# A change to a kernel

A Trainium2 kernel in raw Bass. Each change is traced through the code before it is run; then its result is given, and at the end why.

## The inputs

From the reference program:

~~~python
D_MODEL = 1024
BATCH = 1
SEQ = 128
DEPTH = 4
DEC_BATCH = 1
DEC_SEQ = 1024
PAST_LEN = 128
GRID_W = 64
N_MIXERS = 3
D_INNER = D_MODEL
RMS_EPS = 1e-6
RWKV_HEAD = 64
RWKV_HEADS = D_INNER // RWKV_HEAD
DECAY_LORA = 64
ICL_LORA = 64
GN_EPS = 64e-5
HEAD_DIM = 64
N_HEADS = D_INNER // HEAD_DIM
KV_HEADS = 4
Q_PER_KV = N_HEADS // KV_HEADS
ROPE_FREQS = HEAD_DIM // 4
ROPE_BASE = 10000.0
Q_BLOCK = 128
ATTN_IN_COLS = (N_HEADS + 2 * KV_HEADS) * HEAD_DIM + D_INNER
CONV_W = 3
N_LAYERS_A = (DEPTH + 2) // 3
N_LAYERS_B = (DEPTH + 1) // 3
N_LAYERS_C = DEPTH // 3
kernel_name = 'hybrid_rwkv7_gqa_shortconv_diffusion_step'
~~~

The reference program's inputs, by name, type and shape:

~~~text
x_prompt: float32 [1, 128, 1024]
x_sample: float32 [1, 1024, 1024]
state_rwkv: float32 [1, 2, 2, 16, 64, 64]
cache_k: float32 [1, 1, 128, 4, 64]
cache_v: float32 [1, 1, 128, 4, 64]
c: float32 [1, 1024]
c_ctx: float32 [1024]
norm_pre: float32 [4, 1024]
norm_post: float32 [4, 1024]
w_ada: float32 [4, 1024, 3072]
b_ada: float32 [4, 3072]
rwkv_mu: float32 [2, 6, 1024]
rwkv_w_in: float32 [2, 4, 1024, 1024]
rwkv_decay0: float32 [2, 2, 1024]
rwkv_decay1: float32 [2, 2, 1024, 64]
rwkv_decay2: float32 [2, 2, 64, 1024]
rwkv_icl0: float32 [2, 2, 1024]
rwkv_icl1: float32 [2, 2, 1024, 64]
rwkv_icl2: float32 [2, 2, 64, 1024]
rwkv_k_k: float32 [2, 1024]
rwkv_k_a: float32 [2, 1024]
rwkv_r_k: float32 [2, 16, 64]
rwkv_gn_w: float32 [2, 1024]
rwkv_gn_b: float32 [2, 1024]
rwkv_w_out: float32 [2, 1024, 1024]
attn_w_in: float32 [1, 1024, 2560]
attn_q_norm: float32 [1, 64]
attn_k_norm: float32 [1, 64]
attn_w_out: float32 [1, 1024, 1024]
conv_w_in: float32 [1, 1024, 4096]
conv_w: float32 [1, 3, 1024]
conv_b: float32 [1, 1024]
conv_w_out: float32 [1, 1024, 1024]
~~~

## The kernel

This version passes the check below. Parts that the changes do not touch are left out, as marked.

~~~python
from contextlib import ExitStack
import math
import numpy as np
import concourse.bass as bass
from concourse import mybir
from concourse.alu_op_type import AluOpType as ALU
ACT = mybir.ActivationFunctionType
F32 = mybir.dt.float32
P = 128
D = 1024
NB = D // P
CTX = 128
LAT = 1024
T = CTX + LAT
NT = T // P
NLT = LAT // P
CH = 3
CW = T // CH
HD = 64
# ... lines 20 to 29 left out
def build(nc, io, layers=(0, 1, 2, 3)):
# ... lines 31 to 33 left out
    g.scan_in = dram("scan_in", (NT * NB, 9, P, P))
    g.scan_y = dram("scan_y", (NT * NB, P, 2, P))
    g.state = dram("state_chain", ((NT + 1) * NB, P, 2, HD))
    ctx = ExitStack()
    with ctx:
# ... lines 39 to 44 left out
        g.ident = sb("ident", [P, P])
# ... lines 46 to 51 left out
        g.ps = ctx.enter_context(nc.psum_tensor("ps", [P, 8, 512], F32))
# ... lines 53 to 85 left out
def slot_view(ps_banks):
    return ps_banks[:, :, 0:CW]
def as3(ap):
    return ap.rearrange("p (c n) -> p c n", c=CH)
# ... lines 90 to 102 left out
def phase_start(nc, g):
    io = g.io
    c = chan_layout()
    with ExitStack() as ctx:
# ... lines 107 to 113 left out
        rows = g.arena[0:2, at:at + 3072]
# ... lines 115 to 120 left out
        def _(sp):
            sp.dma_start(cond, io["cond"]).then_inc(cond_ok, 16)
            sp.dma_start(g.ident[:, :], io["ident"]).then_inc(ident_in, 16)
# ... lines 124 to 133 left out
        def _(act):
            act.wait_ge(cond_ok, 16)
            nc.scalar.activation(sig, cond, ACT.Sigmoid).then_inc(sig_ok, 1)
            for layer in range(4):
                for q in range(6):
# ... lines 139 to 141 left out
                    nc.scalar.copy(rows[:, q * 512:(q + 1) * 512], g.ps[0:2, q % 2, :]).then_inc(rows_sb, 1)
        @block.tensor
        def _(pe):
            pe.wait_ge(silu_ok, 1)
            pe.wait_ge(ident_in, 16)
            for layer in range(4):
# ... lines 148 to 158 left out
                for b in range(24):
                    mm = pe.transpose(g.ps[:, 2, 2 * b:2 * b + 2], rows[:, b * P:(b + 1) * P], g.ident[0:2, 0:2])
# ... lines 161 to 187 left out
def norm_matmuls(pe, g, sq, sq_ok, used, banks):
    for b in range(NB):
        pe.wait_ge(sq_ok, b + 1)
        for c in range(CH):
            mm = pe.matmul(g.ps[:, banks + c, 0:CW], g.ones[:, :], sq[b % 2][:, c * CW:(c + 1) * CW],
                           start=b == 0, stop=b == NB - 1)
        mm.then_inc(used, 1)
def phase_prenorm(nc, g, layer):
# ... lines 196 to 200 left out
    with ExitStack() as ctx:
# ... lines 202 to 224 left out
        def _(dve):
            dve.wait_ge(sq_used, NB)
            nc.vector.tensor_scalar(as3(ms), slot_view(g.ps[:, 0:3, :]), 1.0 / D, RMS_EPS, ALU.mult, ALU.add).then_inc(ms_ok, 1)
# ... lines 228 to 251 left out
def multiply(pe, g, rhs, slot, bank, done):
    for k in range(NB):
        for c in range(CH):
            mm = pe.matmul(g.ps[:, bank + c, 0:CW], g.slab[:, slot, k * P:(k + 1) * P], rhs[:, k, c * CW:(c + 1) * CW],
                           start=k == 0, stop=k == NB - 1)
    mm.then_inc(done, 1)
def project(pe, g, rhs, count, n0, slab_in, evacuated, proj_done):
    def one(n, u):
        s = (n0 + u) % WSLOTS
        bank = 3 * ((n0 + u) % 2)
        pe.wait_ge(slab_in[s], 16 * (n // WSLOTS + 1) if isinstance(n, int) else (n - s) * (16 // WSLOTS) + 16)
        if not isinstance(n, int) or n >= 2:
# ... lines 264 to 290 left out
def phase_rwkv_project(nc, g, layer, j):
# ... lines 292 to 294 left out
    with ExitStack() as ctx:
# ... lines 296 to 313 left out
        def _(act):
            for m in range(4):
                arr = (A_R, A_K, A_V, A_G)[m]
                for b in range(NB):
# ... lines 318 to 322 left out
                    nc.scalar.copy(as3(st), slot_view(g.ps[:, 3 * (n % 2):3 * (n % 2) + 3, :])).then_inc(evacuated, 1)
# ... lines 324 to 327 left out
            for m in (4, 5):
# ... lines 329 to 331 left out
                nc.scalar.activation(as3(lora[m - 4]), slot_view(g.ps[:, 3 * (n % 2):3 * (n % 2) + 3, :]), fn).then_inc(evacuated, 1)
# ... lines 333 to 354 left out
def phase_rwkv_lora(nc, g, j):
# ... lines 356 to 362 left out
    with ExitStack() as ctx:
# ... lines 364 to 390 left out
        def _(pe):
            pe.wait_ge(up_in, 16)
            def rates(b):
                for z in range(2):
                    for w in range(2):
# ... lines 396 to 398 left out
                        for c in range(CH):
                            mm = pe.matmul(g.ps[:, c, 0:CW], up[:, (w * 2 + z) * NB + b, :], lora[w][:, c * CW:(c + 1) * CW],
                                           start=True, stop=True)
                        mm.then_inc(up_mm, 1)
            for b in range(NB):
# ... lines 404 to 407 left out
                for c in range(CH):
                    mm = pe.matmul(g.ps[:, 3 + c, 0:CW], g.head_ones[:, :], sq[b % 2][:, c * CW:(c + 1) * CW], start=True, stop=True)
                mm.then_inc(norm_mm, 1)
        @block.scalar
        def _(act):
            for b in range(NB):
                for z in range(2):
                    for w in range(2):
# ... lines 416 to 421 left out
                        nc.scalar.activation(as3(st), slot_view(g.ps[:, 0:3, :]), ACT.Sigmoid, bias=bias).then_inc(up_sb, 1)
# ... lines 423 to 435 left out
        def _(dve):
# ... lines 437 to 446 left out
            for b in range(NB):
# ... lines 448 to 452 left out
                nc.vector.tensor_scalar(as3(root[b % 2]), slot_view(g.ps[:, 3:6, :]), 1e-24, None, ALU.max).then_inc(clamp_ok, 1)
                dve.wait_ge(inv_ok, b + 1)
                nc.vector.tensor_tensor(inv[b % 2], inv[b % 2], kc[b % 2], op=ALU.mult).then_inc(kk_ok, 1)
PAIRS = NT * NB // 2
CTX_PAIRS = NB // 2
MASKS = {name: i for i, name in enumerate(("strict", "incl", "lv0t", "lv1", "lv2", "lv3", "lv4", "lv5", "eye"))}
def phase_scan(nc, g, j):
# ... lines 460 to 482 left out
    hn = take(4, HD)
# ... lines 484 to 496 left out
    bk_rhs, bk_sa = [[bk[:, t] for t in range(2)] for bk in (bk_rhs, bk_sa)]
    b_st = g.ps[:, 6, 0:256].rearrange("p (a n) -> p a n", a=4)
    rows = [slice(0, HD), slice(HD, P)]
    cols = rows
    V = nc.vector
    with ExitStack() as ctx:
        sem = Sems(nc, ctx)
        const_in, init_in, scan_ok, d1_ok, d0_ok, exp_ok, fac_ok, t_ok, kd_ok, b_ok, w_ok, wp_ok = sem(
            "const_in", "init_in", "scan_ok", "d1_ok", "d0_ok", "exp_ok", "fac_ok", "t_ok", "kd_ok", "b_ok", "w_ok", "wp_ok")
# ... lines 506 to 521 left out
        known = lambda q: isinstance(q, int)
        @block.sync
        def _(sp):
# ... lines 525 to 527 left out
            def load_raw(q, p, i):
                for s in range(2):
                    n = 2 * q + s
                    back = (NB - 1 - n) if known(q) and q < CTX_PAIRS else ((NT + 1) * NB - 1) - n
# ... lines 532 to 554 left out
        def _(pe):
            U4 = range(4)
            def chain_rhs(c, p):
# ... lines 558 to 560 left out
                for u in U4:
                    pe.matmul(b_rhs[:, u, :], wA[p][:, u, :], hs[:, u, :], start=True, stop=False)
                    for z in range(2):
                        for h in range(2):
                            mm = pe.matmul(b_rhs[rows[z], u, cols[h]], tak_t[p][h][:, u, cols[z]], tokV[p][:, u, cols[h]],
                                           start=False, stop=h == 1)
                mm.then_inc(rhs_mm, 1)
            def chain_sa(c, p):
                pe.wait_ge(rhs_ok, c + 1)
                for u in U4:
                    for h in range(2):
                        for z in range(2):
                            mm = pe.matmul(b_sa[rows[z], u, cols[h]], inv_t[p][h][:, u, cols[z]], rhs_sb[:, u, cols[h]],
                                           start=True, stop=True)
                mm.then_inc(sa_mm, 1)
            def chain_state(c, p):
                pe.wait_ge(sa_ok, c + 1)
                for u in U4:
                    for h in range(2):
                        pe.matmul(b_st[rows[h], u, :], tokB[p][:, u, cols[h]], sa_sb[:, u, cols[h]], start=True, stop=False)
                        mm = pe.matmul(b_st[rows[h], u, :], tokK[p][:, u, cols[h]], tokV[p][:, u, cols[h]], start=False, stop=True)
                mm.then_inc(st_mm, 1)
            def chain_y(c, p):
                for u in U4:
                    pe.matmul(b_sa[:, u, :], hs[:, u, :], wR[p][:, u, :], start=True, stop=False)
                    for h in range(2):
                        out = b_sa[rows[h], u, :]
# ... lines 588 to 590 left out
            def tok_head(bk, p, h):
                for t, src in enumerate((wB, wK)):
                    for u in U4:
                        mm = pe.transpose(bk[t][:, u, :], src[p][h][rows[h], u, :], g.ident[rows[h], cols[h]])
                mm.then_inc(tok_mm, 1)
            def pair(q, p, i):
# ... lines 597 to 609 left out
                for h in range(2):
                    pe.wait_ge(eye_ok, 2 * q + h + 1)
                    for u in U4:
                        mm = pe.transpose(b_x[h][:, u, :], XT[h][:, u, :], g.ident[:, :])
# ... lines 614 to 616 left out
                for k in range(1, LEVELS - 1):
                    for h in range(2):
# ... lines 619 to 629 left out
                        if k > 1:
                            for u in U4:
                                mm = pe.transpose(b_xt[h][:, u, :], X[h][:, u, :], g.ident[:, :])
# ... lines 633 to 637 left out
                    if k == 4:
                        if chain:
                            pe.wait_ge(hn_ok, 2 * q)
                        for u in U4:
                            mm = pe.transpose(b_rhs[:, u, :], raw[p][:, R_V, u, :], g.ident[:, :])
# ... lines 643 to 652 left out
                for h in range(2):
                    pe.wait_ge(xa_ok, 10 * q + 8 + h + 1)
                    for u in U4:
                        d = u % 2
                        mm = pe.matmul(b_u[h][rows[1 - d], u, 0:HD], tab_t[h][:, u, cols[1 - d]], X[h][:, u, cols[d]], start=True, stop=True)
# ... lines 658 to 660 left out
                    for u in U4:
                        mm = pe.transpose(b_xt[h][:, u, :], X[h][:, u, :], g.ident[:, :])
                    mm.then_inc(t_mm, 1)
                tok_head(bk_rhs, p, 1)
                for h in range(2):
                    pe.wait_ge(u6_ok, 4 * q + 2 * h + 2)
                    pe.wait_ge(xt_ok, 10 * q + 8 + h + 1)
                    for u in U4:
                        d = u % 2
                        mm = pe.matmul(b_x[h][rows[d], u, 0:HD], U[h][:, u, 0:HD], inv_t[p][h][:, u, cols[1 - d]], start=True, stop=True)
# ... lines 671 to 693 left out
        def _(act):
            A = nc.scalar
            def chain_rhs(c):
                act.wait_ge(rhs_mm, c + 1)
                A.copy(rhs_sb, b_rhs).then_inc(rhs_ok, 1)
            def chain_sa(c):
                act.wait_ge(sa_mm, c + 1)
                A.copy(sa_sb, b_sa).then_inc(sa_ok, 1)
# ... lines 702 to 706 left out
            def chain_y(c, p, i):
                act.wait_ge(y_mm, c + 1)
                act.wait_ge(y_stored[p], 16 * i)
                A.copy(ystage[p], b_sa).then_inc(y_ok, 1)
# ... lines 711 to 714 left out
            def exps(q, which=range(6)):
# ... lines 716 to 720 left out
                for e in which:
                    d, out, src, sign = todo[e]
                    A.activation(sd(out)[:, :, d, :], sd(src)[:, :, d, :], ACT.Exp, scale=sign).then_inc(exp_ok, 1)
            def factors(q, p):
                s_ = -DECAY_SCALE
                for d, out, src, col in ((0, f_in[p], cum, HD - 1), (1, f_out[p], cum, HD - 1), (0, f_out[p], d1, P - 1), (1, f_in[p], d1, P - 1)):
                    A.activation(out.rearrange("p (s d) -> p s d", s=2)[:, :, d], sd(src)[:, :, d, col], ACT.Exp, scale=s_).then_inc(fac_ok, 1)
            def tok(q, t, bk, dst):
                act.wait_ge(tok_mm, 3 * q + t + 1)
                A.copy(dst, bk).then_inc(tok_ok, 1)
            def tok_head(q, h, bk, p):
                act.wait_ge(tok_mm, 3 * q + h + 2)
                A.copy(tokB[p][:, :, cols[h]], bk[0])
                A.copy(tokK[p][:, :, cols[h]], bk[1]).then_inc(tok_ok, 1)
            exps(0)
            factors(0, 0)
            def pair(q, p, i):
# ... lines 738 to 743 left out
                for h in range(2):
                    act.wait_ge(x1_mm, 2 * q + h + 1)
                    A.copy(X[h], b_x[h]).then_inc(x1_ok, 1)
                if chain:
                    chain_sa(c)
                for k in range(2, LEVELS):
                    for h in range(2):
                        act.wait_ge(t_mm, 10 * q + 2 * (k - 2) + h + 1)
                        if k == LEVELS - 1:
                            for d in range(2):
                                A.copy(sd(U[h])[rows[1 - d], :, d, 0:HD], sd(b_u[h])[rows[1 - d], :, d, 0:HD]).then_inc(u6_ok, 1)
                        A.copy(XT[h] if k < LEVELS - 1 else inv_t[p][h], b_xt[h]).then_inc(xt_ok, 1)
# ... lines 756 to 771 left out
                for h in range(2):
                    act.wait_ge(f_mm, 2 * q + h + 1)
                    act.wait_ge(xt_ok, 10 * q + 8 + h + 1)
                    for d in range(2):
                        A.copy(sd(inv_t[p][h])[rows[d], :, d, cols[1 - d]], sd(b_x[h])[rows[d], :, d, 0:HD]).then_inc(inv_ok, 1)
# ... lines 777 to 786 left out
        def _(dve):
            def prep_decay(q, p, i):
                dve.wait_ge(raw_in[p], 112 * i + 112)
                dve.wait_ge(exp_ok, 6 * q)
# ... lines 791 to 794 left out
                V.tensor_tensor(d1, cum, cum[:, :, HD - 1:HD].to_broadcast([P, 4, P]), op=ALU.subtract).then_inc(d1_ok, 1)
# ... lines 796 to 803 left out
            def prep_ab(q, p):
                V.tensor_tensor(bb, raw[p][:, R_KK], raw[p][:, R_A], op=ALU.mult).then_inc(b_ok, 1)
                dve.wait_ge(exp_ok, 6 * q + 6)
                V.scalar_tensor_tensor(wA[p], raw[p][:, R_KK], -1.0, eA, op0=ALU.mult, op1=ALU.mult).then_inc(w_ok, 1)
                dve.wait_ge(b_ok, q + 1)
                for h in range(2):
                    V.tensor_tensor(wB[p][h][rows[h]], bb[rows[h]], eB[rows[h]], op=ALU.mult).then_inc(w_ok, 1)
            def wide(f, h):
                return f[rows[h]].rearrange("p (a n) -> p a n", n=1).to_broadcast([HD, 4, HD])
            def start_state(c, p, i, ctx_pair):
# ... lines 814 to 817 left out
                for h in range(2):
                    if ctx_pair:
                        V.memset(hs[rows[h], :, cols[h]], 0.0).then_inc(hs_ok, 1)
                    else:
                        V.tensor_tensor(hs[rows[h], :, cols[h]], hin[p][rows[h]], wide(f_in[p], h), op=ALU.mult).then_inc(hs_ok, 1)
            def new_state(c, p, i):
# ... lines 824 to 826 left out
                for h in range(2):
                    V.tensor_tensor(hn[rows[h]], b_st[rows[h]], hs[rows[h], :, cols[h]], op=ALU.add).then_inc(hn_ok, 1)
                dve.wait_ge(hn_ok, 2 * c + 2)
                dve.wait_ge(h_stored[p], 16 * i)
                V.tensor_tensor(hout[p], hn, f_out[p].rearrange("p (a n) -> p a n", n=1).to_broadcast([P, 4, HD]), op=ALU.mult).then_inc(ho_ok, 1)
            def pair(q, p, i):
# ... lines 833 to 864 left out
                for t, (bk, dst, m) in enumerate(((b_u, tak_t, "strict"), (b_xt, trb_t, "incl"), (b_x, trk_t, "incl"))):
                    for h in range(2):
                        dve.wait_ge(late_mm, 6 * q + 2 * t + h + 1)
                        V.tensor_tensor(sd(dst[p][h]), sd(bk[h]), mask(m), op=ALU.mult).then_inc(late_ok, 1)
# ... lines 869 to 880 left out
        def _(pool):
            def prep(q, p):
                pool.wait_ge(kd_ok, q + 1)
                pool.wait_ge(exp_ok, 6 * q + 6)
                if not known(q) or q >= 2:
                    pool.wait_ge(y_mm, q - 1)
                for h in range(2):
                    nc.gpsimd.tensor_tensor(wK[p][h][rows[h]], kd[rows[h]], eB[rows[h]], op=ALU.mult).then_inc(wp_ok, 1)
# ... lines 889 to 899 left out
def phase_rwkv_finish(nc, g, j):
# ... lines 901 to 908 left out
    V, A = nc.vector, nc.scalar
    with ExitStack() as ctx:
        sem = Sems(nc, ctx)
        y_ok, mean_mm, yc_ok, sq_ok, var_mm, root_ok, inv_ok, yn_ok, ya_ok, as_ok, t_ok, kd_ok, p_ok, bonus_mm, bonus_ok, y2_ok, sig_ok, silu_ok, out_ok = sem(
            "y_ok", "mean_mm", "yc_ok", "sq_ok", "var_mm", "root_ok", "inv_ok", "yn_ok", "ya_ok", "as_ok", "t_ok", "kd_ok", "p_ok", "bonus_mm",
# ... lines 914 to 917 left out
        def _(sp):
            for b in range(NB):
# ... lines 920 to 924 left out
                for i in range(1, NT):
                    sp.dma_start(dst(YB)[:, i], g.scan_y[NB * (NT - i) + NB - 1 - b, :, 1]).then_inc(in_[b % 2], 16)
# ... lines 927 to 929 left out
        def _(pe):
            def heads(src, banks, done):
                for c in range(CH):
                    mm = pe.matmul(g.ps[:, banks + c, 0:CW] if banks < 6 else g.ps[:, 6, 0:CW], g.head_ones[:, :],
                                   src[:, c * CW:(c + 1) * CW], start=True, stop=True)
                mm.then_inc(done, 1)
            for b in range(NB):
# ... lines 937 to 940 left out
                pe.wait_ge(p_ok, b + 1)
# ... lines 942 to 947 left out
        def _(act):
            for b in range(NB):
# ... lines 950 to 953 left out
                A.activation(sig, load[b % 2][:, GG, :], ACT.Sigmoid).then_inc(sig_ok, 1)
# ... lines 955 to 957 left out
                A.activation(sq, yy, ACT.Square).then_inc(sq_ok, 1)
# ... lines 959 to 961 left out
                A.activation(as3(root), slot_view(g.ps[:, 0:3, :]), ACT.Ln, bias=g.eps[:, 0:1], scale=1.0 / HD).then_inc(root_ok, 1)
                act.wait_ge(root_ok, b + 1)
                A.activation(root, root, ACT.Exp, scale=-0.5).then_inc(inv_ok, 1)
        @block.vector
        def _(dve):
            for b in range(NB):
# ... lines 968 to 977 left out
                V.scalar_tensor_tensor(p[b % 2], asum[b % 2], ch(g, "r_k", 8 * j + b), ld[:, RR, :], op0=ALU.mult, op1=ALU.mult).then_inc(p_ok, 1)
                dve.wait_ge(mean_mm, b + 1)
                V.scalar_tensor_tensor(as3(yy), slot_view(g.ps[:, 0:3, :]), -1.0 / HD, as3(yy), op0=ALU.mult, op1=ALU.add).then_inc(yc_ok, 1)
# ... lines 981 to 983 left out
                V.tensor_tensor(as3(bonus), slot_view(g.ps[:, 3:6, :]), as3(ld[:, VV, :]), op=ALU.mult).then_inc(bonus_ok, 1)
# ... lines 985 to 997 left out
        def _(pool):
            for b in range(NB):
                ld = load[b % 2]
                pool.wait_ge(in_[b % 2], 256 * (b // 2 + 1))
                if b >= 2:
                    pool.wait_ge(p_ok, b - 1)
# ... lines 1004 to 1006 left out
def attn_memory(g):
    rest = g.big[3].rearrange("p b t -> p (b t)")
    keys = rest[:, 0:2560].rearrange("p (b t) -> p b t", b=2)
    vals = rest[:, 2560:5120].rearrange("p (t n) -> p t n", n=256)
# ... lines 1011 to 1013 left out
    return keys, vals, wv, cos, sin
def phase_attention_project(nc, g):
    h, q, sg = g.big[0], g.big[1], g.big[2]
    keys, vals, wv, cos, sin = attn_memory(g)
# ... lines 1018 to 1020 left out
    V, A = nc.vector, nc.scalar
    QK = NB + 2
    with ExitStack() as ctx:
# ... lines 1024 to 1032 left out
        def _(sp):
# ... lines 1034 to 1038 left out
            sp.dma_start(vals[:, NT, :], g.io["cv"]).then_inc(ctx_in, 16)
# ... lines 1040 to 1043 left out
            sp.dma_start(g.io["v_out"], vals[:, 0, :]).then_inc(out_st, 16)
# ... lines 1045 to 1047 left out
        def _(pe):
            pe.wait_ge(v_in, 16)
            for t in range(NT):
# ... lines 1051 to 1063 left out
            def norm_rot(n):
# ... lines 1065 to 1068 left out
                for c in range(CH):
                    mm = pe.matmul(g.ps[:, 3 + c, 0:CW], g.head_ones[:, :], sq[:, c * CW:(c + 1) * CW], start=True, stop=True)
                mm.then_inc(norm_mm, 1)
                pe.wait_ge(qw_ok, n + 1)
                for c in range(2):
                    mm = pe.matmul(g.ps[:, 6 + c, :], rot, dest(n)[:, CTX + c * LC:CTX + (c + 1) * LC], start=True, stop=True)
                mm.then_inc(rot_mm, 1)
            pe.wait_ge(v_ok, NT)
            pe.wait_ge(tab_in, 48)
            for n in range(QK):
                proj(n)
                if n:
                    norm_rot(n - 1)
            proj(QK)
            norm_rot(QK - 1)
            for n in range(QK + 1, 18):
                proj(n)
        @block.scalar
        def _(act):
            for t in range(NT):
                act.wait_ge(v_mm, t + 1)
                A.copy(vals[:, t, :], g.ps[:, 6 + t % 2, 0:256]).then_inc(v_ok, 1)
            def inverse_root(n):
                act.wait_ge(ms_ok, n)
                A.activation(inv, inv, ACT.Ln).then_inc(root_ok, 1)
                act.wait_ge(root_ok, n)
                A.activation(inv, inv, ACT.Exp, scale=-0.5).then_inc(inv_ok, 1)
            for n in range(QK):
                act.wait_ge(proj_done, n + 1)
                w = ch(g, "q_norm" if n < NB else "k_norm", 0)
                A.activation(as3(dest(n)), slot_view(g.ps[:, 0:3, :]), ACT.Copy, scale=w).then_inc(qw_ok, 1)
                if n:
                    act.wait_ge(norm_mm, n)
                A.activation(as3(sq), slot_view(g.ps[:, 0:3, :]), ACT.Square).then_inc(sq_ok, 1)
                if n:
                    inverse_root(n)
            inverse_root(QK)
            for n in range(NB):
                act.wait_ge(proj_done, QK + n + 1)
                if n:
                    act.wait_ge(silu_ok, n)
                else:
                    act.wait_ge(norm_mm, QK)
                A.activation(as3(sq), slot_view(g.ps[:, 0:3, :]), ACT.Sigmoid).then_inc(sig_ok, 1)
        @block.vector
        def _(dve):
            for n in range(QK):
                dve.wait_ge(norm_mm, n + 1)
                V.tensor_scalar(as3(inv), slot_view(g.ps[:, 3:6, :]), 1.0 / HD, RMS_EPS, ALU.mult, ALU.add).then_inc(ms_ok, 1)
                dve.wait_ge(rot_mm, n + 1)
                lat = dest(n)[:, CTX:T]
                V.tensor_tensor(t1[:, 0:LAT].rearrange("p (c n) -> p c n", c=2), g.ps[:, 6:8, :],
                                sin.rearrange("p (c n) -> p c n", c=2), op=ALU.mult).then_inc(s_ok, 1)
                V.tensor_tensor(lat, lat, cos, op=ALU.mult).then_inc(c_ok, 1)
                dve.wait_ge(s_ok, n + 1)
                dve.wait_ge(c_ok, n + 1)
                V.tensor_tensor(t1[:, 0:LAT], t1[:, 0:LAT], lat, op=ALU.add).then_inc(t_ok, 1)
                dve.wait_ge(t_ok, n + 1)
                dve.wait_ge(inv_ok, n + 1)
                V.tensor_tensor(lat, t1[:, 0:LAT], inv[:, CTX:T], op=ALU.mult).then_inc(q_ok, 1)
                V.tensor_tensor(dest(n)[:, 0:CTX], dest(n)[:, 0:CTX], inv[:, 0:CTX], op=ALU.mult).then_inc(q_ok, 1)
                dve.wait_ge(q_ok, 2 * n + 2)
            for n in range(NB):
                dve.wait_ge(sig_ok, n + 1)
                V.tensor_tensor(as3(sg[:, n, :]), slot_view(g.ps[:, 0:3, :]), as3(sq), op=ALU.mult).then_inc(silu_ok, 1)
                dve.wait_ge(silu_ok, n + 1)
def phase_attention(nc, g):
    q, sg = g.big[1], g.big[2]
    keys, vals, _, _, _ = attn_memory(g)
    free = g.big[0].rearrange("p b t -> p (b t)")
    qz = [[free[:, (2 * i + h) * T:(2 * i + h + 1) * T] for h in range(2)] for i in range(2)]
    prob = [free[:, (4 + i) * T:(5 + i) * T] for i in range(2)]
    prob_t = [free[:, (6 + i) * T:(7 + i) * T] for i in range(2)]
    small = g.extra
    nmax, bias, rsum, rinv = [[small[:, 4 * k + i:4 * k + i + 1] for i in range(2)] for k in range(4)]
    V, A = nc.vector, nc.scalar
    SCALE = HD ** -0.5
    UNITS = 2 * NT
    rows = [slice(0, HD), slice(HD, P)]
    with ExitStack() as ctx:
        sem = Sems(nc, ctx)
        zero_ok, qz_ok, sc_mm, max_ok, bias_ok, exp_ok, rinv_ok, p_ok, tr_mm, tr_ok, pv_mm, o_ok = sem(
            "zero_ok", "qz_ok", "sc_mm", "max_ok", "bias_ok", "exp_ok", "rinv_ok", "p_ok", "tr_mm", "tr_ok", "pv_mm", "o_ok")
        block = ctx.enter_context(nc.Block())
        def batches(t):
            return ((0, 1),) if t == 0 else ((0, 4), (4, 4), (8, 1))
        BATCHES = 2 * (1 + 3 * NLT)
        def batch_at(u):
            return sum(len(batches(v // 2)) for v in range(u))
        @block.gpsimd
        def _(pool):
            for i in range(2):
                for h in range(2):
                    nc.gpsimd.memset(qz[i][h], 0.0).then_inc(zero_ok, 1)
            pool.wait_ge(zero_ok, 4)
            for b in range(NB):
                i = b % 2
                if b >= 2:
                    pool.wait_ge(sc_mm, UNITS * (b - 1))
                for h in range(2):
                    nc.gpsimd.tensor_copy(qz[i][h][rows[h]], q[rows[h], b, :]).then_inc(qz_ok, 1)
        @block.tensor
        def _(pe):
            def scores(b, i, kv, u):
                t, h = u // 2, u % 2
                s = u % 2
                n = UNITS * b + u
# ... lines 1176 to 1182 stand in the diff
                else:
                    for c in range(CH):
                        mm = pe.matmul(g.ps[:, 3 * s + c, 0:CW], lhs, keys[:, kv, CTX + c * CW:CTX + (c + 1) * CW], start=True, stop=True)
                mm.then_inc(sc_mm, 1)
            def values(b, kv, u):
                t, h = u // 2, u % 2
                s = u % 2
# ... lines 1190 to 1195 stand in the diff
                        pe.wait_ge(tr_ok, bt + m - 1)
                    for k in range(kn):
                        mm = pe.transpose(g.ps[:, bk, k * P:(k + 1) * P], prob[s][:, (k0 + k) * P:(k0 + k + 1) * P], g.ident[:, :])
                    mm.then_inc(tr_mm, 1)
                nk = 1 if t == 0 else 9
                for m, (k0, kn) in enumerate(batches(t)):
                    pe.wait_ge(tr_ok, bt + m + 1)
                    for k in range(k0, k0 + kn):
                        tile = 0 if t == 0 else 1 + k
                        mm = pe.matmul(g.ps[rows[h], 3 * s, CW:512], vals[:, tile, (2 * kv + h) * HD:(2 * kv + h + 1) * HD],
                                       prob_t[s][:, k * P:(k + 1) * P], start=k == 0, stop=k == nk - 1)
# ... lines 1207 to 1215 stand in the diff
            blocks(2, 0, 0)
            blocks(3, 1, 0)
            with pe.Fori(2, 4) as r:
                for i in range(2):
                    blocks(2 * r + i, i, 1)
        def soft_loops(eng, fn):
            with eng.Fori(1, 4) as r:
                for i in range(2):
                    fn(2 * r + i, i)
        @block.scalar
        def _(act):
            def head(b, u):
                t, s = u // 2, u % 2
                n = UNITS * b + u
                act.wait_ge(bias_ok, n + 1)
                if not isinstance(b, int) or n >= 2:
                    act.wait_ge(pv_mm, n - 1)
                src = g.ps[:, 3 * s, 0:P] if t == 0 else slot_view(g.ps[:, 3 * s:3 * s + 3, :])
                dst = prob[s][:, 0:P] if t == 0 else as3(prob[s])
                A.activation(dst, src, ACT.Exp, bias=bias[s], scale=SCALE, accum_out=rsum[s]).then_inc(exp_ok, 1)
            def tail(b, u):
                t, s = u // 2, u % 2
                bt = BATCHES * b + batch_at(u)
                for m, (k0, kn) in enumerate(batches(t)):
                    act.wait_ge(tr_mm, bt + m + 1)
                    bk = 6 + (batch_at(u) + m) % 2
# ... lines 1242 to 1251 stand in the diff
        @block.vector
        def _(dve):
            def head(b, u):
                t, s = u // 2, u % 2
                n = UNITS * b + u
                dve.wait_ge(sc_mm, n + 1)
                if t == 0:
                    V.tensor_reduce(nmax[s], g.ps[:, 3 * s, 0:P], mybir.AxisListType.X, ALU.max).then_inc(max_ok, 1)
                else:
                    V.tensor_reduce(nmax[s], slot_view(g.ps[:, 3 * s:3 * s + 3, :]), mybir.AxisListType.XY, ALU.max).then_inc(max_ok, 1)
                dve.wait_ge(max_ok, n + 1)
                if not isinstance(b, int) or n >= 2:
                    dve.wait_ge(exp_ok, n - 1)
                V.tensor_scalar(bias[s], nmax[s], -SCALE, None, ALU.mult).then_inc(bias_ok, 1)
            def mid(b, u):
                t, s = u // 2, u % 2
                n = UNITS * b + u
                w = P if t == 0 else T
                dve.wait_ge(exp_ok, n + 1)
                V.reciprocal(rinv[s], rsum[s]).then_inc(rinv_ok, 1)
                dve.wait_ge(rinv_ok, n + 1)
                V.tensor_scalar(prob[s][:, 0:w], prob[s][:, 0:w], rinv[s], None, ALU.mult).then_inc(p_ok, 1)
            def tail(b, u):
                t, h = u // 2, u % 2
                n = UNITS * b + u
                dve.wait_ge(pv_mm, n + 1)
                gate = (sg[rows[h], b, t * P:(t + 1) * P] if isinstance(b, int)
                        else sg[rows[h], bass.ds(b, 1), t * P:(t + 1) * P].rearrange("p o n -> p (o n)"))
# ... lines 1280 to 1296 stand in the diff
            dve.wait_ge(o_ok, NB * UNITS)
def phase_conv(nc, g):
    h, og = g.big[0], g.big[1]
    t = g.big[2]
    cs, uu, cv, gg, sig = [t[:, i, :] for i in range(5)]
    V, A = nc.vector, nc.scalar
    with ExitStack() as ctx:
        sem = Sems(nc, ctx)
        proj_done, evacuated, c_ok, u_ok, w1_ok, w0_ok, w2_ok, b_ok, sig_ok, silu_ok, out_ok = sem(
            "proj_done", "evacuated", "c_ok", "u_ok", "w1_ok", "w0_ok", "w2_ok", "b_ok", "sig_ok", "silu_ok", "out_ok")
        slab_in = [sem(f"slab_in{i}") for i in range(WSLOTS)]
        block = ctx.enter_context(nc.Block())
        @block.sync
        def _(sp):
            load_slabs(sp, g, w_base("conv"), 4 * NB, slab_in, proj_done)
        @block.tensor
        def _(pe):
            def block_of(b, first=False):
                for u in range(4):
                    pe.wait_ge(slab_in[u % 2], 32 * b + 16 * (u // 2) + 16)
                    if u == 2:
                        pe.wait_ge(c_ok, b + 1)
                    elif u == 3:
                        pe.wait_ge(evacuated, 3 * b + 1)
                    elif not first:
                        pe.wait_ge(evacuated, 3 * b - 1 + u)
                    multiply(pe, g, h, u % 2, 3 * (u % 2), proj_done)
            block_of(0, True)
            with pe.Fori(1, NB) as b:
                block_of(b)
        @block.scalar
        def _(act):
            for b in range(NB):
                act.wait_ge(proj_done, 4 * b + 1)
                if b:
                    act.wait_ge(u_ok, b)
                A.copy(as3(cs), slot_view(g.ps[:, 0:3, :])).then_inc(c_ok, 1)
                act.wait_ge(proj_done, 4 * b + 4)
                if b:
                    act.wait_ge(silu_ok, b)
                A.activation(as3(sig), slot_view(g.ps[:, 3:6, :]), ACT.Sigmoid).then_inc(sig_ok, 1)
        @block.vector
        def _(dve):
            for b in range(NB):
                w = lambda i: ch(g, "conv_w", 8 * i + b)
                dve.wait_ge(proj_done, 4 * b + 2)
                dve.wait_ge(c_ok, b + 1)
                V.tensor_tensor(as3(uu), slot_view(g.ps[:, 3:6, :]), as3(cs), op=ALU.mult).then_inc(evacuated, 1)
                dve.wait_ge(evacuated, 3 * b + 1)
                V.tensor_scalar(cv, uu, w(1), ch(g, "conv_b", b), ALU.mult, ALU.add).then_inc(w1_ok, 1)
                dve.wait_ge(w1_ok, b + 1)
                for _, a0, a1 in token_ranges():
                    V.scalar_tensor_tensor(cv[:, a0 + 1:a1], uu[:, a0:a1 - 1], w(0), cv[:, a0 + 1:a1], op0=ALU.mult, op1=ALU.add).then_inc(w0_ok, 1)
                dve.wait_ge(w0_ok, 2 * b + 2)
                for i, (_, a0, a1) in enumerate(token_ranges()):
                    V.scalar_tensor_tensor(cv[:, a0:a1 - 1], uu[:, a0 + 1:a1], w(2), cv[:, a0:a1 - 1], op0=ALU.mult, op1=ALU.add).then_inc(w2_ok, 1)
                dve.wait_ge(w2_ok, 2 * b + 2)
                V.tensor_copy(g.flag[:, 2:3], g.flag[:, 1:2]).then_inc(u_ok, 1)
                dve.wait_ge(proj_done, 4 * b + 3)
                V.tensor_tensor(as3(cv), slot_view(g.ps[:, 0:3, :]), as3(cv), op=ALU.mult).then_inc(evacuated, 1)
                dve.wait_ge(evacuated, 3 * b + 2)
                dve.wait_ge(sig_ok, b + 1)
                V.tensor_tensor(as3(gg), slot_view(g.ps[:, 3:6, :]), as3(sig), op=ALU.mult).then_inc(evacuated, 1)
                dve.wait_ge(evacuated, 3 * b + 3)
                dve.wait_ge(u_ok, b + 1)
                V.tensor_tensor(og[:, b, :], cv, gg, op=ALU.mult).then_inc(silu_ok, 1)
                dve.wait_ge(silu_ok, b + 1)
def residual(nc, g, ada, tmp, b, x_ok):
    for c, a0, a1 in token_ranges():
        nc.vector.scalar_tensor_tensor(g.x[:, b, a0:a1], tmp[:, b, a0:a1], ada[:, 16 + b, c:c + 1], g.x[:, b, a0:a1],
                                       op0=ALU.mult, op1=ALU.add).then_inc(x_ok, 1)
def phase_output(nc, g, layer):
    kind = MIXER[layer]
    og = (g.big[0], g.big[2], g.big[1])[kind]
    base = (w_base("rwkv", layer // 3) + W_RWKV, w_base("attn") + 18, w_base("conv") + 32)[kind]
    m = g.big[3]
    tmp = g.big[0] if kind else g.big[1]
    work = (g.big[2], g.big[1], g.big[2])[kind]
    sq = [work[:, i, :] for i in range(2)]
    ms, root, rstd = work[:, 2, :], work[:, 3, :], work[:, 4, :]
    ada = g.ada[:, layer]
    V, A = nc.vector, nc.scalar
    with ExitStack() as ctx:
# ... lines 1380 to 1393 left out
        def _(act):
            for b in range(NB):
                act.wait_ge(proj_done, b + 1)
                A.copy(as3(m[:, b, :]), slot_view(g.ps[:, 3 * (b % 2):3 * (b % 2) + 3, :])).then_inc(evacuated, 1)
            act.wait_ge(evacuated, NB)
            for b in range(NB):
                if b >= 2:
                    act.wait_ge(sq_used, b - 1)
                A.activation(sq[b % 2], m[:, b, :], ACT.Square).then_inc(sq_ok, 1)
            act.wait_ge(ms_ok, 1)
            A.activation(root, ms, ACT.Ln).then_inc(root_ok, 1)
            act.wait_ge(root_ok, 1)
            A.activation(rstd, root, ACT.Exp, scale=-0.5).then_inc(rstd_ok, 1)
        @block.vector
        def _(dve):
            dve.wait_ge(sq_used, NB)
            V.tensor_scalar(as3(ms), slot_view(g.ps[:, 0:3, :]), 1.0 / D, RMS_EPS, ALU.mult, ALU.add).then_inc(ms_ok, 1)
# ... lines 1411 to 1427 left out
def constants():
# ... lines 1429 to 1449 left out
    out["ident"] = np.eye(P, dtype=np.float32)
    out["ones"] = np.ones((P, P), np.float32)
    out["head_ones"] = (row // HD == col // HD).astype(np.float32)
    f = HD // 4
    inv = np.float32(10000.0) ** (-np.arange(f, dtype=np.float32) / np.float32(f))
    pos = np.arange(LAT)
    axis = np.stack([pos // 64, pos % 64]).astype(np.float32)
    d = np.arange(P) % HD
# ... lines 1458 to 1473 left out
def layout(i):
# ... lines 1475 to 1488 left out
    cols = np.concatenate([np.arange(h * HD, (h + 1) * HD) for h in order])
# ... lines 1490 to 1500 left out
    for a, n in enumerate(("rwkv_decay2", "rwkv_icl2")):
# ... lines 1502 to 1507 left out
    st = f["state_rwkv"][0].transpose(0, 1, 2, 4, 3).reshape(2, 2, NB, P, HD)
    io["state_in"] = np.stack([st[:, 0], st[:, 1, ::-1]], 3)
    ka = f["rwkv_k_a"].reshape(2, NB, P)
    both = np.stack([ka, ka[:, ::-1]], -1)
    both = np.tile(both.reshape(2, 4, 2, P, 2), (1, NT, 1, 1, 1))
    io["ka"] = both.transpose(0, 1, 3, 2, 4).reshape(2, PAIRS, P, 4)
    return {k: np.ascontiguousarray(v) for k, v in io.items()}
OUTS = {"y": (P, NB, T), "state_out": (2, NB, P, 2, HD), "k_out": (P, 2, P), "v_out": (P, 256)}
# ... lines 1516 to 1519 left out
def unpack(r):
# ... lines 1521 to 1523 left out
    both = np.stack([fwd, bwd], 1).reshape(2, 2, 16, HD, HD).transpose(0, 1, 2, 4, 3)
    k = r["out_k_out"].transpose(2, 1, 0).reshape(1, 1, CTX, 4, HD)
    v = r["out_v_out"].reshape(1, 1, CTX, 4, HD)
# ... lines 1527 to 1536 left out
~~~

## The check

Each version is built for the chip and then run in the instruction-level simulator with its race detector on. The run must end, and the outputs must be finite and agree with the reference within bounds. A version can fail by a data race, a semaphore race, a deadlock, NaN or inf, wrong values, a read of memory that it has not written, or a refusal by the build. The simulator fills memory that was never written with NaN and refuses most reads of bytes that still belong to an earlier tile.

## Change 1, to the kernel above

~~~diff
--- before.py
+++ after.py
@@ -1176,7 +1176,7 @@
                 if u == 0:
                     pe.wait_ge(qz_ok, 2 * b + 2)
                 if not isinstance(b, int) or n >= 2:
-                    pe.wait_ge(o_ok, n - 1)
+                    pe.wait_ge(exp_ok, n - 1)
                 lhs = qz[i][h][:, t * P:(t + 1) * P]
                 if t == 0:
                     mm = pe.matmul(g.ps[:, 3 * s, 0:P], lhs, keys[:, kv, 0:P], start=True, stop=True)
@@ -1190,6 +1190,8 @@
                 n = UNITS * b + u
                 bt = BATCHES * b + batch_at(u)
                 pe.wait_ge(p_ok, n + 1)
+                if not isinstance(b, int) or n >= 2:
+                    pe.wait_ge(o_ok, n - 1)
                 for m, (k0, kn) in enumerate(batches(t)):
                     bk = 6 + (batch_at(u) + m) % 2
                     if not isinstance(b, int) or b > 0 or batch_at(u) + m >= 2:
@@ -1207,9 +1209,10 @@
                 mm.then_inc(pv_mm, 1)
             def blocks(b, i, kv):
                 scores(b, i, kv, 0)
+                scores(b, i, kv, 1)
                 for u in range(UNITS):
-                    if u + 1 < UNITS:
-                        scores(b, i, kv, u + 1)
+                    if u + 2 < UNITS:
+                        scores(b, i, kv, u + 2)
                     values(b, kv, u)
             blocks(0, 0, 0)
             blocks(1, 1, 0)
@@ -1242,10 +1245,11 @@
                     A.copy(prob_t[s][:, k0 * P:(k0 + kn) * P], g.ps[:, bk, 0:kn * P]).then_inc(tr_ok, 1)
             def blocks(b, i):
                 head(b, 0)
+                head(b, 1)
                 for u in range(UNITS):
-                    if u + 1 < UNITS:
-                        head(b, u + 1)
                     tail(b, u)
+                    if u + 2 < UNITS:
+                        head(b, u + 2)
             blocks(0, 0)
             blocks(1, 1)
             soft_loops(act, blocks)
@@ -1280,17 +1284,14 @@
                 V.tensor_tensor(gate, g.ps[rows[h], 3 * (u % 2), CW:512], gate, op=ALU.mult).then_inc(o_ok, 1)
             def blocks(b, i):
                 head(b, 0)
+                head(b, 1)
                 for u in range(UNITS):
-                    if u + 1 < UNITS:
-                        head_wait = u + 1
-                        if u >= 1:
-                            tail(b, u - 1)
-                        mid(b, u)
-                        head(b, head_wait)
-                    else:
+                    mid(b, u)
+                    if u:
                         tail(b, u - 1)
-                        mid(b, u)
-                        tail(b, u)
+                    if u + 2 < UNITS:
+                        head(b, u + 2)
+                tail(b, UNITS - 1)
             blocks(0, 0)
             blocks(1, 1)
             soft_loops(dve, blocks)
~~~

### Trace

1. Hunks in order.
- Hunk 1, PE `scores`: the guard for n >= 2 becomes `exp_ok >= n - 1` in place of `o_ok >= n - 1`. It touches PSUM banks 3s..3s+2, columns 0:CW (CW = 384).
- Hunk 2, PE `values`: adds `o_ok >= n - 1` after `p_ok >= n + 1`. It touches bank 3s, columns 384:512.
- Hunk 3, PE `blocks`: the order becomes scores 0, scores 1, then scores u+2 ahead of values u.
- Hunk 4, ScalarE `blocks`: head 0, head 1, then tail u, head u+2. It touches `prob`, `prob_t`, `rsum`, `bias`, the score banks 3s..3s+2 and banks 6/7.
- Hunk 5, VectorE `blocks`: head 0, head 1, then mid u, tail u-1, head u+2, and tail 17 at the end.
No shape, operand or allocation changes. UNITS = 18 and s = h = u % 2.

2. Queues for b = 0, with S = scores, V = values, H = head, T = tail, M = mid.
- PE: S0 S1 S2 V0 S3 V1 S4 V2 ... S17 V15 V16 V17.
- ScalarE: H0 H1 T0 H2 T1 H3 ... T15 H17 T16 T17.
- VectorE: H0 H1 M0 H2 M1 T0 H3 M2 T1 H4 ... M17 T16 T17.
`sc_mm`, `exp_ok`, `p_ok`, `pv_mm` and `o_ok` are still raised once per unit in ascending n, `tr_mm` and `tr_ok` once per batch. Per block, `sc_mm`, `exp_ok`, `p_ok`, `pv_mm` and `o_ok` gain 18 each, and `tr_mm` and `tr_ok` gain 2·(1+24) = 50 = BATCHES.

3. Is there a cycle of waits?
- S2 needs `exp_ok >= 1`, from ScalarE H0, which needs `bias_ok >= 1` from VectorE H0 after S0. It is met.
- V0 needs `p_ok >= 1`, from M0 after `exp_ok >= 1`. M0 follows H1, which needs only S1.
- ScalarE T0 waits `tr_mm >= 1`, from V0's transpose. V0 waits `tr_ok >= 1` and then raises `pv_mm` to 1.
- ScalarE H2 waits `bias_ok >= 3` (VectorE H2, after S2 and `exp_ok >= 1`) and `pv_mm >= 1`. Both are met.
- S3 needs `exp_ok >= 2` from ScalarE H1, already issued. V1 needs M1, then ScalarE T1, which follows H2.
- S4 needs `exp_ok >= 3` (H2). V2 needs `p_ok >= 3` and `o_ok >= 1`. VectorE runs M1, T0 (needs `pv_mm >= 1`), H3 (needs S3), M2 (needs `exp_ok >= 3`). All are satisfiable.
- Middle trip u = 9: S11 needs exp of unit 9. ScalarE H9 follows T7 and needs `pv_mm >= 8` (V7), and both precede S11 on PE.
- End: V17 needs `o_ok >= 16` (T15, issued at u = 16) and M17. In block 1, S(n=18) needs `exp_ok >= 17` and S(n=19) needs `exp_ok >= 18`. VectorE T17 needs `pv_mm >= 18` from V17.
No wait points backwards, so the phase does not hang.

4. Score columns 0:384: does S(n) overwrite scores of unit n-2 too early? The readers are `V.tensor_reduce(nmax[s], ...)` and the Exp `A.activation(dst, src, ACT.Exp, ...)`. `exp_ok >= n - 1` is the completion of exp n-2. That exp waited `bias_ok >= n - 1`, which came after `dve.wait_ge(max_ok, n + 1)` of unit n-2. Both reads are finished before the overwrite, so these bytes are ordered.

5. SBUF buffers under the new order.
- `prob[s]`: exp n waits `pv_mm >= n - 1`, which comes after the transposes of unit n-2 that read it.
- `rsum[s]`: exp n overwrites what the reciprocal in M(n-2) reads. The chain M(n-2) → `p_ok` → V(n-2) → `pv_mm >= n - 1` orders them.
- `bias[s]`: guarded by `dve.wait_ge(exp_ok, n - 1)`.
- `prob_t[s]`: T(n) follows H(n) on ScalarE, and H(n) waited `pv_mm >= n - 1`, the end of the matmuls of unit n-2 that read it.
- `qz`: `pool.wait_ge(sc_mm, UNITS * (b - 1))` counts the same 18 per block.
Each of these has a semaphore behind it.

6. Columns 384:512 of bank 3s, the PV output `g.ps[rows[h], 3 * s, CW:512]`. V(n) rewrites what VectorE T(n-2) reads, and the new `pe.wait_ge(o_ok, n - 1)` orders those same bytes. Is the accumulation group broken by a `start=True` score matmul? S(n+2) is issued before V(n) and S(n+4) after V(n+1). The Trainium skill, "PSUM — Partial Sum Buffer", states that matmuls start and complete in program order and that a first matmul clears bits, not data. No score matmul falls inside the nine PV matmuls, so the sums stay intact.

7. The scores and the PV output share bank 3s: bank 0 for even units and bank 3 for odd units. The Trainium skill, "PSUM — Partial Sum Buffer", states that two engines on one bank and quadrant at once collide even at disjoint columns, reads against reads included, and that guarding must be by bank and quadrant. Is PE's PV write in V0 kept apart from the readers of the scores of unit 2?
- V0 writes bank 0, partitions 0:64, columns 384:512. Its waits are `p_ok >= 1` and `tr_ok >= 1`.
- VectorE H2 runs `V.tensor_reduce(nmax[s], slot_view(g.ps[:, 0:3, :]), ...)` over all 128 partitions of banks 0..2. Its only wait is `sc_mm >= 3`.
- S2 precedes V0 on PE, so `sc_mm` reaches 3 before V0's matmul. VectorE issues H2 directly after M0, the instruction that releases V0.
- In the other direction, V0 waits for nothing that H2 raises. `tr_ok >= 1` comes from ScalarE T0, which precedes ScalarE H2 and depends on neither `max_ok >= 3` nor `bias_ok >= 3`.
The PE write and the VectorE read meet on bank 0, quadrants 0 and 1, with no order either way. The reduce covers 1152 elements at one per cycle, about 1.2 µs at 0.96 GHz, while a single transpose and one copy lie between `p_ok` and the PV matmul. Before the change, S(n+2) came after V(n) and waited `o_ok >= n + 1`, so bank 3s held one unit at a time.

8. Further pairs on the same banks.
- VectorE T0 reads bank 0, partitions 0:64, after `pv_mm >= 1`. ScalarE exp 2 reads banks 0..2 after `pv_mm >= 1` and `bias_ok >= 3`. One increment releases both, which gives a ScalarE read against a VectorE read in one bank.
- S4 writes bank 0 after `exp_ok >= 3`, while T0 raises `o_ok` to 1 and only V2 waits for that. The removed wait `o_ok >= n - 1` in `scores` had kept score writes behind the gate read.
- The pair of step 7 repeats on bank 3, partitions 64:128, for V1 against VectorE H3, and for every unit up to V15 against H17 in all eight blocks.

9. Weighing. The waits form no cycle (step 3), the byte-level hazards are closed (steps 4 to 6), the semaphore counts are unchanged and the build sees no new operand. The fault met first is the unordered PE write of V0 against the VectorE reduce of unit 2 on bank 0. It is absent from the wait graph on every schedule. The pairs of step 8 follow it. The columns are disjoint, so a detector working only by address would let it through, but the check counts a PSUM bank conflict as a data race. The forecast is a failure by a bank conflict at unit 0 of block 0 in `phase_attention`.

Verdict before the run: it fails with a data race (chance of passing: 14 in 100).

### Result

The version failed with a data race.

~~~text
PsumBankConflict: PSUM bank conflict (core 0): PE WRITE(ps) and the earlier DVE READ(ps) both use PSUM bank 0, partitions 0-31, and nothing orders them: the earlier instruction is DVE instruction #2118 and engine PE is only synchronized with DVE instructions through #2117.
Prior Instruction I-13980 : DVE TensorReduce wait:S[sc_mm_10]>=3 out=[dt.float32@extra_set:[[1280, 128], [1, 1]]] in=[dt.float32@ps_set:[[4096, 128], [512, 3], [1, 384]]] op=AluOpType.max axis=AxisListType.XY  update:S[max_ok_10]++1
Current Instruction I-9781 :  PE Matmult wait:S[tr_ok_10]>=1 out=[dt.float32@ps_set+384:[[4096, 64], [1, 128]]] in=[dt.float32@arena_set+6912:[[36864, 128], [1, 128]], dt.float32@arena_set+30208:[[36864, 128], [1, 64]]] start_tensor_calc=True stop_tensor_calc=True tile_size=(128, 64) tile_position=(0, 0)  update:S[pv_mm_10]++1
~~~

## Trying a fix

Step 7 found it: the PE Matmult, released by `tr_ok_10` >= 1, writes columns from 384 in bank 0 for V0; DVE TensorReduce #2118, after `sc_mm_10` >= 3, is H2. Moving the PV output to bank 6 + s keeps the lookahead and clears step 8's pairs.

~~~diff
--- before.py
+++ after.py
@@ -1191,6 +1191,6 @@
                 bt = BATCHES * b + batch_at(u)
                 pe.wait_ge(p_ok, n + 1)
-                if not isinstance(b, int) or n >= 2:
-                    pe.wait_ge(o_ok, n - 1)
+                if not isinstance(b, int) or n >= 1:
+                    pe.wait_ge(o_ok, n)
                 for m, (k0, kn) in enumerate(batches(t)):
                     bk = 6 + (batch_at(u) + m) % 2
@@ -1202,8 +1202,8 @@
                 nk = 1 if t == 0 else 9
                 for m, (k0, kn) in enumerate(batches(t)):
-                    pe.wait_ge(tr_ok, bt + m + 1)
+                    pe.wait_ge(tr_ok, bt + len(batches(t)))
                     for k in range(k0, k0 + kn):
                         tile = 0 if t == 0 else 1 + k
-                        mm = pe.matmul(g.ps[rows[h], 3 * s, CW:512], vals[:, tile, (2 * kv + h) * HD:(2 * kv + h + 1) * HD],
+                        mm = pe.matmul(g.ps[rows[h], 6 + s, CW:512], vals[:, tile, (2 * kv + h) * HD:(2 * kv + h + 1) * HD],
                                        prob_t[s][:, k * P:(k + 1) * P], start=k == 0, stop=k == nk - 1)
                 mm.then_inc(pv_mm, 1)
@@ -1282,5 +1282,5 @@
                 gate = (sg[rows[h], b, t * P:(t + 1) * P] if isinstance(b, int)
                         else sg[rows[h], bass.ds(b, 1), t * P:(t + 1) * P].rearrange("p o n -> p (o n)"))
-                V.tensor_tensor(gate, g.ps[rows[h], 3 * (u % 2), CW:512], gate, op=ALU.mult).then_inc(o_ok, 1)
+                V.tensor_tensor(gate, g.ps[rows[h], 6 + u % 2, CW:512], gate, op=ALU.mult).then_inc(o_ok, 1)
             def blocks(b, i):
                 head(b, 0)
~~~

Score banks 0 to 5 now hold only scores. PV waits for every transpose copy of its unit, and the next unit's transposes wait `o_ok >= n`, so banks 6 and 7 pass between PE, ScalarE and VectorE in order. T(n-1) follows M(n) directly and needs only V(n-1), so no cycle appears. A stale same-engine buffer or a semaphore ordering fault hidden by the first stop remains possible, but the recounted chains favour a pass. Chance of passing: 88 in 100.

The patched version passed the check.

The pass confirms that the bank conflict is gone and that no other fault shows; the patched version was not run on a chip. The patch cures the fault and keeps the scores two units ahead. The try's sentence that T(n-1) follows M(n) directly holds inside a block only: at a block's end T17 follows T16 and comes before the next block's M, which closes no cycle either. The patch gives up two overlaps: PV matmuls with their own unit's later copies, and transposes with the preceding gate read. The first batch needs only `o_ok >= n - 1`, since its bank is 6 + s; no run tested the two waits separately.

## Why change 1 failed

The deciding rule comes from the message and from the Trainium skill, "PSUM — Partial Sum Buffer": two engines on one bank and quadrant must be ordered, even at disjoint columns. Before the change, `pe.wait_ge(o_ok, n - 1)` in `scores` held one unit per bank.

A chip would be harmed where the two accesses overlap in time: the skill reports status 1004 and wrong reads (not run for this kernel).

The trace in hindsight. The forecast of the change was right, and step 7 decided it. The result settles the doubt of step 9: disjoint columns of one bank are reported. The further pairs of step 8 (gate read against exp 2, S4 against the gate read) and the repeat on bank 3 (V1 against H3) follow from the code but are not confirmed by the run, since the message reports only the first pair. The patched version has none of them, because its PV output lies in banks 6 and 7.

To carry over. When a change deepens a pipeline or weakens a wait and two results share a PSUM bank at different columns, list every engine's access per bank and quadrant for the units now in flight together, and find an ordering through semaphores and queue order for each pair on two different engines. Ordering the same bytes is not enough.
